# A change to a kernel

A Trainium2 kernel in raw Bass. Each change is traced through the code before it is run; then its result is given, and at the end why.

## The inputs

From the reference program:

~~~python
D_MODEL = 1024
BATCH = 1
SEQ = 1024
DEPTH = 2
DEC_BATCH = 8
DEC_SEQ = 8
PAST_LEN = 8192
PAGE_SIZE = 128
N_MIXERS = 2
N_RET_LAYERS = (DEPTH + 1) // 2
N_SSM_LAYERS = DEPTH // 2
RET_HEADS = 4
RET_DK = D_MODEL // RET_HEADS
RET_DV = 2 * RET_DK
RET_VW = RET_HEADS * RET_DV
RET_IN = 2 * RET_HEADS * RET_DK + 2 * RET_VW
SSM_DINNER = 2 * D_MODEL
SSM_HEADDIM = 64
SSM_HEADS = SSM_DINNER // SSM_HEADDIM
SSM_GROUPS = 8
SSM_DSTATE = 128
SSM_CONV = 4
SSM_CONVDIM = SSM_DINNER + 2 * SSM_GROUPS * SSM_DSTATE
SSM_IN = 2 * SSM_DINNER + 2 * SSM_GROUPS * SSM_DSTATE + SSM_HEADS
CHUNK = 128
ROPE_BASE = 10000.0
EPS = 1e-6
kernel_name = "retnet_mamba2_interleaved_decode_step"
_drawn_inputs = setup_inputs
def setup_inputs(seed: int = 0) -> dict:
    key = jax.random.key(seed)
    ks = jax.random.split(key, 24)
    nr, ns = N_RET_LAYERS, N_SSM_LAYERS
    f32 = jnp.float32
    dt0 = jnp.exp(jax.random.uniform(ks[17], (ns, SSM_HEADS), f32) * (math.log(0.1) - math.log(0.001)) + math.log(0.001))
    return {
        "x_prompt": jax.random.normal(ks[0], (BATCH, SEQ, D_MODEL), f32),
        "x_sample": jax.random.normal(ks[1], (DEC_BATCH, DEC_SEQ, D_MODEL), f32),
        "state_ret": 0.1 * jax.random.normal(ks[2], (nr, DEC_BATCH, RET_HEADS, RET_DK, RET_DV), f32),
        "state_ssm": 0.1 * jax.random.normal(ks[3], (ns, DEC_BATCH, SSM_HEADS, SSM_DSTATE, SSM_HEADDIM), f32),
        "state_conv": jax.random.normal(ks[4], (ns, DEC_BATCH, SSM_CONV - 1, SSM_CONVDIM), f32),
        "ret_norm": 1.0 + 0.02 * jax.random.normal(ks[5], (nr, D_MODEL), f32),
        "ret_w_in": jax.random.normal(ks[6], (nr, D_MODEL, RET_IN), f32) * D_MODEL ** -0.5,
        "ret_head_norm": 1.0 + 0.02 * jax.random.normal(ks[7], (nr, RET_VW), f32),
        "ret_w_out": jax.random.normal(ks[8], (nr, RET_VW, D_MODEL), f32) * RET_VW ** -0.5,
        "ssm_norm": 1.0 + 0.02 * jax.random.normal(ks[9], (ns, D_MODEL), f32),
        "ssm_w_in": jax.random.normal(ks[10], (ns, D_MODEL, SSM_IN), f32) * D_MODEL ** -0.5,
        "ssm_conv_w": jax.random.normal(ks[11], (ns, SSM_CONV, SSM_CONVDIM), f32) * SSM_CONV ** -0.5,
        "ssm_conv_b": 0.01 * jax.random.normal(ks[12], (ns, SSM_CONVDIM), f32),
        "ssm_dt_bias": dt0 + jnp.log(-jnp.expm1(-dt0)),
        "ssm_a_log": jnp.log(jax.random.uniform(ks[13], (ns, SSM_HEADS), f32, 1.0, 16.0)),
        "ssm_d": 1.0 + 0.02 * jax.random.normal(ks[14], (ns, SSM_HEADS), f32),
        "ssm_gate_norm": 1.0 + 0.02 * jax.random.normal(ks[15], (ns, SSM_DINNER), f32),
        "ssm_w_out": jax.random.normal(ks[16], (ns, SSM_DINNER, D_MODEL), f32) * SSM_DINNER ** -0.5,
        "final_norm": 1.0 + 0.02 * jax.random.normal(ks[18], (D_MODEL,), f32),
    }
def setup_inputs(seed=0):
    import zlib
    import numpy as np
    out = dict(_drawn_inputs(seed))
    spreads = {}
    factors = {'ret_head_norm': 3.385,
     'ssm_conv_b': 3.686,
     'ssm_d': 7.986,
     'ssm_gate_norm': 4.233,
     'final_norm': 2.895}
    for name, (base, spread) in spreads.items():
        noise = np.random.default_rng([zlib.crc32(name.encode()), seed]).standard_normal(out[name].shape)
        drawn = base * np.exp(spread * noise) if base else spread * noise
        out[name] = __import__('jax').numpy.asarray(drawn.astype(out[name].dtype))
    for name, factor in factors.items():
        out[name] = (out[name] * factor).astype(out[name].dtype)
    return out
~~~

## The kernel

This version passes the check below. Parts that the changes do not touch are left out, as marked.

~~~python
import numpy as np
import concourse.bass as bass
from concourse import mybir
from contextlib import ExitStack
F32 = mybir.dt.float32
F32R = mybir.dt.float32r
ALU = mybir.AluOpType
ACT = mybir.ActivationFunctionType
P = 128
D = 1024
SEQ = 1024
DB, DS = 8, 8
# ... lines 13 to 19 left out
RH, RDK, RDV = 4, 256, 512
RIN = 2 * RH * RDK + 2 * RH * RDV
INNER = 2 * D
KI = INNER // P
SG, SHG, SDS, SHD = 8, 4, 128, 64
# ... lines 25 to 33 left out
B = 8
# ... lines 35 to 77 left out
def held(eng, sem, value, passed):
    eng.wait_ge(sem, value)
    eng.sem_inc(passed, 1)
def phase_heads(nc, sb, ps, sem, A, qk_out, vg_out, first_loads):
# ... lines 82 to 99 left out
    with ExitStack() as ctx:
# ... lines 101 to 127 left out
        bank = ps(ctx, "p1ps", [P, 8, BANK])
# ... lines 129 to 165 left out
        with nc.Block() as block:
# ... lines 167 to 330 left out
            def _(act):
# ... lines 332 to 345 left out
                def roots(t):
                    w = TILES[t][2]
                    dma_wait(act, x_in[t], 2 if TILES[t][0] * HT + TILES[t][1] < SEQ < TILES[t][0] * HT + TILES[t][1] + w else 1)
                    m = ms[0:w, t:t + 1]
                    nc.scalar.activation(junk[0:w, 0:D], xin[0:w, t % XB, :], ACT.Square, accum_out=m).then_inc(squared, 1)
                    act.wait_ge(squared, t + 1)
                    nc.scalar.activation(m, m, ACT.Ln, bias=eps[0:w, 0:1], scale=1.0 / D).then_inc(log, 1)
                    act.wait_ge(log, t + 1)
                    nc.scalar.activation(m, m, ACT.Exp, scale=-0.5).then_inc(root, 1)
# ... lines 355 to 399 left out
                for t in range(NT + 1):
                    if t < NT:
                        roots(t)
# ... lines 403 to 631 left out
def phase_retention(nc, sb, ps, sem, A, O, qk_in, vg_in, g_dram, ss_dram, weights, spare, first_loads, next_tile, stale):
# ... lines 633 to 635 left out
    with ExitStack() as ctx:
# ... lines 637 to 645 left out
        S = sb(ctx, "r_S", [P, NK, RDV], F32)
# ... lines 647 to 673 left out
        (rows_out, zeroed, paired, samples_in, gates_in, S_out, k_t, v_t, sc_mm, k_ev, v_ev, sc_ev, q_dec, q_hi, q_own,
         y_mm, squared, sq_half, sq_sum, gated, ss_mm, ss_ev, st_mm, st_add, s_high, s_low, cr_mm, cr_ev, k_own, halves,
         sb_mm, sb_add, v_high, k_high) = (sem("r_" + n) for n in (
             "rows_out", "zeroed", "paired", "samples_in", "gates_in", "S_out", "k_t", "v_t", "sc_mm", "k_ev", "v_ev",
             "sc_ev", "q_dec", "q_hi", "q_own", "y_mm", "squared", "sq_half", "sq_sum", "gated", "ss_mm", "ss_ev", "st_mm",
             "st_add", "s_high", "s_low", "cr_mm", "cr_ev", "k_own", "halves", "sb_mm", "sb_add", "v_high",
# ... lines 680 to 705 left out
        with nc.Block() as block:
            @block.sync
            def _(sp):
# ... lines 709 to 724 left out
                def load_state(x):
                    wait(sp, sb_add, x - 1)
# ... lines 727 to 751 left out
                for t in range(STEPS):
# ... lines 753 to 767 left out
                    if t == STEPS - 3:
# ... lines 769 to 771 left out
                        next_tile.load(sp)
# ... lines 773 to 781 left out
                for i in range(3):
                    n = RH * (1 if i == 2 else NCH // 2)
                    next_tile.unfinished += [(g_out[i], 16 * n), (ss_out[i], 16 * n)]
                next_tile.unfinished += [(state_out[1], 16 * STEPS // 2)]
            @block.tensor
            def _(pe):
# ... lines 788 to 821 left out
                def sample(x):
# ... lines 823 to 838 left out
                    wait(pe, sb_add, x)
# ... lines 840 to 909 left out
            def _(act):
# ... lines 911 to 967 left out
                def store_sample(x):
                    act.wait_ge(sb_add, x + 1)
# ... lines 970 to 1014 left out
                next_tile.roots(act)
# ... lines 1016 to 1061 left out
            def _(dve):
# ... lines 1063 to 1080 left out
                def sample_state(x):
                    dve.wait_ge(sb_mm, x + 1)
                    if x >= 2:
                        dma_wait(dve, state_out[x % 2], x // 2)
                    nc.vector.scalar_tensor_tensor(s_out[:, x % 2, :, :], s_in[:, x % 2, :, :], rcol[:, x // NCH, 3:4],
                                                   sb_ps[:, :, :], ALU.mult, ALU.add).then_inc(sb_add, 1)
# ... lines 1087 to 1115 left out
                next_tile.constants(dve)
# ... lines 1117 to 1119 left out
                for t in range(STEPS):
                    h, c = divmod(t, NCH)
                    if t >= 2:
                        sample_state(t - 2)
# ... lines 1124 to 1142 left out
                sample_state(STEPS - 2)
                state_low(STEPS - 1)
                next_tile.scale_all(dve)
                sample_state(STEPS - 1)
                gate_samples(RH - 1)
def phase_ssd(nc, sb, ps, sem, A, O, block0, xn_dram, last_group, params, rows_dram, dtail, lnb, etot, etot_s, g_dram, ss_dram, weights, next_tile, stale):
# ... lines 1149 to 1158 left out
    with ExitStack() as ctx:
# ... lines 1160 to 1205 left out
        bank = ps(ctx, "s_ps", [P, 6, BANK])
# ... lines 1207 to 1215 left out
        names = ("in0", "in1", "in2", "in3", "ins", "sin0", "sin1", "stored0", "stored1", "S_stored", "turned", "tok", "vt",
                 "sc_mm", "dif", "dec", "sc", "y_mm", "er", "part", "yd", "gated", "sq", "sq_sum", "ss_mm", "ss_ev",
                 "g_out0", "g_out1", "g_out2", "ss_out0", "ss_out1", "ss_out2", "st_mm", "st_dec", "st_add", "sb_mm", "s_mid",
                 "sb_add", "b_own", "b_high", "b_low", "v_high", "v_low",
# ... lines 1220 to 1225 left out
        early, consts, passed, zeroed = sem("s_early"), sem("s_consts"), sem("s_passed"), sem("s_zeroed")
# ... lines 1227 to 1267 left out
        def store_sample(eng, g, c):
            held(eng, q["sb_add"], 8 * g + c + 1 + B, passed)
# ... lines 1270 to 1277 left out
        with nc.Block() as block:
            @block.sync
            def _(sp):
# ... lines 1281 to 1285 left out
                    sp.dma_start(dst, src.unsqueeze(0).to_broadcast([P, SHG, width(c)])).then_inc(s, 16)
                def load_chunk(g, c, used):
                    held(sp, q["gated"], used + B, passed)
                    load_sums(g, c, cr[:, c % SL, :, :], q[f"in{c % SL}"])
                def load_samples(g):
                    held(sp, q["er"], 8 * (g - 1) + 2 + B, passed)
                    held(sp, q["dif"], prep(g - 1, NCH) + 1 + B, passed)
                    load_sums(g, NCH, crws[:, :, :], q["ins"])
                def load_state(g, c, used):
                    held(sp, q["s_mid"], used + B, passed)
                    held(sp, q["sb_mm"], used + B, passed)
                    src = A["state_ssm"][0, c, bass.ds(g * SHG, SHG), :, :]
                    sp.dma_start(s_in[:, c % 2, :, :], src.rearrange("h n p -> n h p")).then_inc(q[f"sin{c % 2}"], 16)
                def store_gated(g, c):
                    held(sp, q["gated"], 9 * g + c + 1 + B, passed)
                    dst = (g_dram[1] if c == NCH else g_dram[0][c])[:, bass.ds(g * (W // P), W // P), :]
                    sp.dma_start(dst, gn[:, slot(c), :, 0:width(c)]
                                 ).then_inc(q[f"g_out{slot(c)}"], 16)
                def store_sums(g, c):
                    held(sp, q["ss_ev"], 9 * g + c + 1 + B, passed)
                    sp.dma_start(ss_dram[bass.ds(g, 1), cols(c)], ssr[:, slot(c), 0:width(c)]
                                 ).then_inc(q[f"ss_out{slot(c)}"], 16)
                def group(g, first=False, more=True, beyond=True):
                    for c in range(NCH):
                        if more and c in (0, 1, 2, 4):
                            load_weights(g + 1, 5 if c == 4 else c + 2)
                        elif more and beyond and c in (5, 6):
                            load_weights(g + 2, c - 5)
                        if c == 0 and not first:
                            store_gated(g - 1, NCH)
                            store_sums(g - 1, NCH - 1)
                            store_sums(g - 1, NCH)
                        if c + SL < NCH or more:
                            load_chunk(g + (c + SL) // NCH, (c + SL) % NCH, 9 * g + c + 1)
                        if c == NCH - 1 and not more:
                            sp.wait_ge(tails_taken, NCH)
                            sp.dma_start(O["conv_prompt"][0, 0, :, :], tail_rows[0:TAP - 1, :]).then_inc(tails_stored, 16)
                            sp.dma_start(O["conv_sample"][0, :, :, :].rearrange("b w c -> (b w) c"),
                                         tail_rows[TAP - 1:CTAIL, :]).then_inc(tails_stored, 16)
                            store_state(sp, g)
                        store_gated(g, c)
                        if c:
                            store_sums(g, c - 1)
                        if c == 1 and more:
                            load_samples(g + 1)
                        if not more:
                            if c == 0:
                                sp.wait_ge(q["p_mm"], NU * SG + B)
                                for x in range(2, NCH):
                                    sp.dma_start(s_in_last[:, x - 2, :, :], A["state_ssm"][0, x, g * SHG:(g + 1) * SHG, :, :
                                                                                           ].rearrange("h n p -> n h p")).then_inc(last_in, 16)
                                sp.wait_ge(q["fin"], NT6 * SG + B)
                                sp.wait_ge(q["tails"], CT + B)
                                weights.load_gain(sp)
                            if c == 3:
                                n = 16 * (NCH // 2 * (SG - 1) + 1) + B
# ... lines 1342 to 1348 stand in the diff
                for done, n in block0.unfinished:
                    dma_wait(sp, done, n)
                block0.load_x(sp, 2)
                for dst, src in ((crows[0:TAP, :], A["ssm_conv_w"][0, :, :]), (crows[TAP:TAP + 1, :], A["ssm_conv_b"]),
                                 (crows[TAP + 1:CROWS, :], A["state_conv"][0, :, :, :].rearrange("b w c -> (b w) c"))):
                    sp.dma_start(dst, src).then_inc(c_in, 16)
                sp.dma_start(ident[:, :], A["ident"]).then_inc(c_in, 16)
                block0.load_x(sp, 3)
                sp.dma_start(draw[:, :, :], A["ssm_w_in"][0, :, SIN - H:SIN].rearrange("(k p) n -> p k n", p=P)
                             ).then_inc(d_loaded, 16)
                for dst, src in ((dbias, A["ssm_dt_bias"]), (alog, A["ssm_a_log"])):
                    sp.dma_start(dst[:, :], src.rearrange("a h -> h a"), allow_slow_non_contiguous=True).then_inc(d_loaded, 16)
                for dst, name in ((ones, "ones"), (upto, "upto"), (upto_s, "upto_s"), (same_s, "same_s"), (dseq, "seqcol")):
                    sp.dma_start(dst[:, :], A[name]).then_inc(d_loaded, 16)
                load_weights(0, 2)
                load_weights(0, 3)
                sp.dma_start(least[:, :], A["least"]).then_inc(early, 16)
                d_v = A["ssm_d"][0, :].rearrange("(t i) -> i t", i=P // SHD)
                for i in range(P // SHD):
                    sp.dma_start(dcol[i * SHD:(i + 1) * SHD, :], d_v[i:i + 1, :].to_broadcast([SHD, KI]),
                                 allow_slow_non_contiguous=True).then_inc(consts, 16)
                for dst, name in ((least_s, "least_s"), (seqcol, "seqcol_four")):
                    sp.dma_start(dst[:], A[name]).then_inc(consts, 16)
                load_state(0, 0, 0)
                load_state(0, 1, 0)
                load_weights(0, 4)
                load_weights(0, 5)
                sp.wait_ge(trd, 9)
                sp.dma_start(rows_dram, rows[:, :]).then_inc(rows_out, 16)
                dma_wait(sp, rows_out, 1)
                for c in range(SL):
                    load_chunk(0, c, 0)
                load_weights(1, 0)
                load_weights(1, 1)
                steps_over(sp)
                load_sums(0, NCH, crws[:, :, :], q["ins"])
                for x in stale:
                    sp.sem_clear(x)
                group(0, first=True)
                with sp.Fori(0, 2) as i:
                    group(2 * i + 1)
                    group(2 * i + 2)
                group(5)
                group(6, beyond=False)
                group(7, more=False)
                store_sample(sp, SG - 1, NCH - 1)
                store_gated(SG - 1, NCH)
                store_sums(SG - 1, NCH - 1)
                store_sums(SG - 1, NCH)
                for i in range(3):
                    n = 16 * SG * (1 if i == 2 else NCH // 2) + B
                    next_tile.unfinished += [(q[f"g_out{i}"], n), (q[f"ss_out{i}"], n)]
            @block.tensor
            def _(pe):
                for n in own_counts:
                    pe.sem_inc(q[n], B)
                def unit(G, S, order=None):
                    j, b = S // BLK, S % BLK
                    n = S if order is None else order
                    if b == 0:
                        held(pe, q["w_lo"], NT6 * G + j + 1 + B, passed)
                    held(pe, q["p_ev"], NU * G + n - 1 + B, passed)
                    passes = ((whi, hi), (whi, lo), (wlo, hi))
                    for k in range(KD):
                        if order is not None and j == 0 and k % (KD // 2) == 0:
                            pe.wait_ge(x_low, 2 * b + k // (KD // 2) + 1)
                        for i, (wt, x) in enumerate(passes):
                            last = nc.tensor.matmul(pr_ps[:, n % 2, 0:TB], wt[:, j % 2, k, :], x[:, k, b * TB:(b + 1) * TB],
                                                    start=(k == 0 and i == 0), stop=(k == KD - 1 and i == 2))
                    last.then_inc(q["p_mm"], 1)
                def turn(g, c, par):
                    n, r = prep(g, c), width(c)
                    held(pe, q["tok"], n + B, passed)
                    nc.tensor.transpose(t_ps[0:r, 0:P], zb[par][:, 0, cols(c)], ident[:, :])
                    for k in range(NX):
                        last = nc.tensor.transpose(t_ps[0:r, P + k * P:2 * P + k * P], zb[par][:, XS + k, cols(c)], ident[:, :])
                    last.then_inc(q["turned"], 1)
                def scores(g, c, par):
                    n, r = prep(g, c), width(c)
                    held(pe, q["sc"], n + B, passed)
                    nc.tensor.matmul(sc_ps[0:r, 0:r], zb[par][:, 0, cols(c)], zb[par][:, 1, cols(c)], start=True, stop=True
                                     ).then_inc(q["sc_mm"], 1)
                def squares(g, c, wide=SHD):
                    n, r = 9 * g + c, width(c)
                    pe.wait_ge(q["sq_sum"], n + 1 + B)
                    pe.wait_ge(q["ss_ev"], n + B)
                    nc.tensor.matmul(ss_ps[0:wide, 0:r], ones[:, 0:wide], sq[:, 0, 0:r], start=True, stop=True
                                     ).then_inc(q["ss_mm"], 1)
# ... lines 1437 to 1449 stand in the diff
                def outputs(x, weights, r):
                    for h in range(SHG):
                        half = slice((h % 2) * SHD, (h % 2 + 1) * SHD)
                        last = nc.tensor.matmul(y_ps[half, h // 2, 0:r], x[:, h * SHD:(h + 1) * SHD], weights[:, h, :],
                                                start=True, stop=True)
                    last.then_inc(q["y_mm"], 1)
                def group(g, par, first=False, more=True):
                    for c in range(NCH):
                        following = c + 1 < NCH or more
                        g1, c1 = after(g, c)
                        par1 = par if c + 1 < NCH else 1 - par
                        s, n = c % 2, 9 * g + c
                        if following:
                            if c1 == 0:
                                held(pe, q["fin"], NT6 * g1 + ZS + B, passed)
                            turn(g1, c1, par1)
                        if more:
                            unit(g + 1, 3 * c)
                        if c:
                            pe.wait_ge(q["yd"], n + B)
                            pe.wait_ge(q["st_add"], 8 * g + c + B)
                            for k in range(NX):
                                nc.tensor.matmul(x_ps[:, k, :], S_now[:, (c - 1) % 2, 2 * k:2 * k + 2, :].rearrange(
                                    "p h n -> p (h n)"), zb[par][:, 1, cols(c)], start=True, stop=True)
                        pe.wait_ge(q["vt"], prep(g, c) + 1 + B)
                        pe.wait_ge(q["st_add"], 8 * g + c + B)
                        nc.tensor.matmul(st_ps[:, 0:W], btok[:, s, :], vt[:, s, :, :].rearrange("p h n -> p (h n)"),
                                         start=True, stop=True).then_inc(q["st_mm"], 1)
                        if following:
                            scores(g1, c1, par1)
                        if c == 0 and not first:
                            squares(g - 1, NCH - 1, P)
                        if more:
                            unit(g + 1, 3 * c + 1)
                        pe.wait_ge(q["sc"], prep(g, c) + 1 + B)
                        pe.wait_ge(q["yd"], n + B)
                        outputs(xtok[:, s, :], dec[:, s, :, :], P)
                        if c:
                            squares(g, c - 1)
                        elif not first:
                            squares(g - 1, NCH)
                        if c == 0:
                            turn(g, NCH, par)
                        if c == 1:
                            held(pe, q["v_low"], g + 1 + B, passed)
                            sample(g, 0, par, more)
                        if more:
                            unit(g + 1, 3 * c + 2)
                        if c == 0:
                            scores(g, NCH, par)
                        else:
                            sample(g, c, par, more)
                        if not more:
                            if c == 0:
                                pe.wait_ge(q["tails"], CT + B)
                                pe.wait_ge(q["p_ev"], NU * SG + B)
                            for x in range(2) if c == 0 else range(c + 1, min(c + 2, NCH)):
# ... lines 1507 to 1583 left out
            def _(act):
# ... lines 1585 to 1662 left out
                        act.wait_ge(q["yd"], 9 * g + c - 1 + B)
                    for i in range(2):
                        rows = slice(i * SHD, (i + 1) * SHD)
                        last = nc.scalar.activation(dst[rows, :, :], src[rows, :, :].rearrange(
                            "p (k i) t -> p i k t", i=2)[:, i, :, :], ACT.Exp)
                    last.then_inc(q["er"], 1)
                def square(g, c):
                    n, r = 9 * g + c, width(c)
                    act.wait_ge(q["gated"], n + 1 + B)
                    act.wait_ge(q["ss_mm"], n + B)
                    nc.scalar.activation(sq[:, :, 0:r], gn[:, slot(c), :, 0:r], ACT.Square).then_inc(q["sq"], 1)
                def take_sums(g, c):
                    r = width(c)
                    act.wait_ge(q["ss_mm"], 9 * g + c + 1 + B)
                    act.wait_ge(q[f"ss_out{slot(c)}"], taken(g, c))
                    nc.scalar.activation(ssr[:, slot(c), 0:r], ss_ps[0:1, 0:r], ACT.Copy).then_inc(q["ss_ev"], 1)
                def own(g, c):
                    act.wait_ge(q["sb_mm"], 8 * g + c - 1 + B)
                    nc.scalar.activation(bm[0:STACK, c % 2, :], bst[0:STACK, c // 4, :], ACT.Copy,
                                         scale=seqcol[0:STACK, c:c + 1]).then_inc(q["b_own"], 1)
                def sample_keys_high(g):
                    act.wait_ge(q["tok"], prep(g, NCH) + 1 + B)
                    for u in range(2):
                        for rows in quarters[0:2]:
                            last = nc.scalar.activation(bst[rows, u, :], btoks[quarters[u], :], ACT.Copy)
                    last.then_inc(q["b_high"], 1)
                def sample_values_high(g):
                    held(act, q["vt"], prep(g, NCH) + 1 + B, passed)
                    for u in range(2):
                        for rows in (quarters[u], quarters[2]):
                            last = nc.scalar.activation(vst[rows, u, :], vts[quarters[u], :, :].rearrange("p h n -> p (h n)"),
                                                        ACT.Copy)
                    last.then_inc(q["v_high"], 1)
                def conv_rows_out(c):
                    act.wait_ge(tails_turned, c + 1)
                    nc.scalar.activation(tail_rows[:, c * BANK:(c + 1) * BANK], pr_ps[0:CTAIL, c % 2, :], ACT.Copy).then_inc(tails_taken, 1)
                def group(g, par, first=False, more=True, beyond=True):
                    for c in range(NCH):
                        following = c + 1 < NCH or more
                        g1, c1 = after(g, c)
                        if c == 1:
                            held(act, q["b_low"], g + 1 + B, passed)
                            own(g, 0)
                        if c:
                            own(g, c)
                        if following:
                            by_tokens(g1, c1)
                        if more:
                            project(g + 1, 3 * c, 1 - par, beyond)
                        if following:
                            decay(g1, c1, dec[:, c1 % 2, :, :])
                            if c1:
                                exp_sums(g1, c1, er[:, c1 % 2, :, :], cr[:, c1 % SL, :, :])
                        if c and not more:
                            if c == 1:
                                nc.scalar.preload_act_table_set("natural_log_exp_and_others")
                                conv_rows_out(0)
# ... lines 1720 to 1725 stand in the diff
                        if more:
                            project(g + 1, 3 * c + 1, 1 - par, beyond)
                        if c:
                            take_sums(g, c - 1)
                            if c > 1:
                                store_sample(act, g, c - 1)
                        elif not first:
                            take_sums(g - 1, NCH)
                        if c == 0:
                            by_tokens(g, NCH)
                        if more:
                            project(g + 1, 3 * c + 2, 1 - par, beyond)
                        square(g, c)
                        if c == 1:
                            store_sample(act, g, 0)
                        if c == 0:
                            decay(g, NCH, decs)
                            exp_sums(g, NCH, ers, crws)
                            sample_keys_high(g)
                            sample_values_high(g)
# ... lines 1746 to 1753 stand in the diff
                        ks = slice(i * KD // 2, (i + 1) * KD // 2)
                        nc.scalar.activation(hi[:, ks, b * TB:(b + 1) * TB], xraw[b][:, ks, :], ACT.Copy).then_inc(x_high, 1)
                def conv_rows():
                    for i in range(2):
                        act.wait_ge(c_turned, i + 1)
                        src = tk[:, i, 0:per * CROWS].rearrange("p (k r) -> p k r", r=CROWS)
                        dst = params[:, i * per:(i + 1) * per, :]
                        nc.scalar.activation(dst[:, :, 0:TAP + 1], src[:, :, 0:TAP + 1], ACT.Copy, scale=0.5).then_inc(c_taken, 1)
                        nc.scalar.activation(dst[:, :, TAP + 1:], src[:, :, TAP + 1:], ACT.Copy).then_inc(c_taken, 1)
                def step_weights():
                    dma_wait(act, d_loaded, 8)
                    nc.scalar.activation(dhi[:, :, :], draw[:, :, :], ACT.Copy).then_inc(d_high, 1)
                    nc.scalar.activation(nega[:, :], alog[:, :], ACT.Exp).then_inc(step, 1)
                def softplus(i):
                    if i == 0:
                        act.wait_ge(mm, 1)
                        nc.scalar.activation(y[:, :].rearrange("p (b t) -> p b t", b=BLK), dt_ps[0:H, :, 0:TB], ACT.Identity,
                                             bias=dbias[:, 0:1]).then_inc(step, 1)
                        act.wait_ge(step, 2)
                        nc.scalar.activation(e[:, :], y[:, :], ACT.Abs).then_inc(step, 1)
                    else:
                        act.wait_ge(step, 3)
                        nc.scalar.activation(e[:, :], e[:, :], ACT.Exp, scale=-1.0).then_inc(step, 1)
                        act.wait_ge(step, 4)
                        nc.scalar.activation(e[:, :], e[:, :], ACT.Ln, bias=1.0).then_inc(step, 1)
                def step_exponents():
                    act.wait_ge(trd, 8)
                    nc.scalar.activation(dtail[:, :, :], dtail[:, :, :], ACT.Exp).then_inc(step, 1)
                    nc.scalar.activation(etot[:, :, :], tot_ps[:, 0:NCH * H].rearrange("p (c h) -> p c h", h=H),
                                         ACT.Exp).then_inc(step, 1)
                    act.wait_ge(clamped, 1)
                    nc.scalar.activation(lnb[:, 0:NCH, :], lnb[:, 0:NCH, :], ACT.Ln)
                    nc.scalar.activation(lnb[0:NS, NCH, :], lnb[0:NS, NCH, :], ACT.Ln).then_inc(step, 1)
                def sample_exponents():
                    act.wait_ge(sums, 4)
                    nc.scalar.activation(etot_s[:, :, :], tot_ps[:, 256:512].rearrange("p (b h) -> p b h", h=H),
                                         ACT.Exp).then_inc(step, 1)
                nc.scalar.preload_act_table_set("natural_log_exp_and_others")
                weights_high(0, 1)
                block_high(1)
                act.wait_ge(zeroed, 2)
                for i in range(EARLY):
                    S = early_unit(i)
                    evacuate(0, S, 0, i)
                    if i in (1, 3):
                        block_high(2 + i // 2)
                    if i == 5:
                        conv_rows()
                        step_weights()
                    if S % BLK == BLK - 1:
                        first_tap(0, S // BLK, 0, i + 1)
                weights_high(0, 2)
                weights_high(0, 3)
                softplus(0)
                for S in range(EARLY, NU):
                    if S == EARLY + 1:
# ... lines 1810 to 1840 left out
            def _(pool):
# ... lines 1842 to 1884 left out
                def group(g, par, first=False, more=True):
                    for c in range(NCH):
# ... lines 1887 to 1908 left out
                        held(pool, q["sb_add"], 8 * g + c + B, passed)
# ... lines 1910 to 1941 left out
            def _(dve):
# ... lines 1943 to 1997 left out
                    nc.vector.tensor_tensor(dst[0:r, :, :], dst[0:r, :, :], sc_ps[0:r, 0:r].unsqueeze(1).to_broadcast([r, SHG, r]),
                                            ALU.mult).then_inc(q["sc"], 1)
                def outputs(g, c, par):
                    n, r = 9 * g + c, width(c)
                    dve.wait_ge(q["y_mm"], n + 1 + B)
                    if c:
                        crossed, by = (xs_ps, ers) if c == NCH else (x_ps, er[:, c % 2, :, :])
                        dve.wait_ge(q["er"], 8 * g + (2 if c == NCH else c if c < 2 else c + 1) + B)
                        nc.vector.tensor_tensor(yc[:, :, 0:r], crossed[:, :, 0:r], by[:, :, 0:r], ALU.mult).then_inc(q["part"], 1)
                        dve.wait_ge(q["part"], 16 * g + 2 * c - 1 + B)
                    dve.wait_ge(q["gated"], n + B)
                    for k in range(NX):
                        last = nc.vector.scalar_tensor_tensor(
                            yd[:, k, 0:r], zb[par][:, XS + k, cols(c)], dcol[:, bass.ds(g * NX + k, 1)],
                            yc[:, k, 0:r] if c else y_ps[:, k, 0:r], ALU.mult, ALU.add)
                    if c:
                        last.then_inc(q["part"], 1)
                        dve.wait_ge(q["part"], 16 * g + 2 * c + B)
                        last = nc.vector.tensor_tensor(yd[:, :, 0:r], yd[:, :, 0:r], y_ps[:, :, 0:r], ALU.add)
                    last.then_inc(q["yd"], 1)
                def sample_keys_low(g):
                    held(dve, q["b_high"], g + 1 + B, passed)
                    held(dve, q["b_own"], 8 * g + B, passed)
                    for u, rows in enumerate(quarters[0:2]):
                        last = nc.vector.tensor_tensor(bst[quarters[2], u, :], btoks[rows, :], bst[rows, u, :], ALU.subtract)
                    last.then_inc(q["b_low"], 1)
                def sample_values_low(g):
                    held(dve, q["v_high"], g + 1 + B, passed)
                    for u, rows in enumerate(quarters[0:2]):
                        last = nc.vector.tensor_tensor(vst[quarters[1 - u], u, :], vts[rows, :, :].rearrange("p h n -> p (h n)"),
                                                       vst[rows, u, :], ALU.subtract)
                    last.then_inc(q["v_low"], 1)
                def sample_state(g, c):
                    s = c % 2
                    dve.wait_ge(q["sb_mm"], 8 * g + c + 1 + B)
                    dve.wait_ge(q["s_mid"], 8 * g + c + 1 + B)
                    dve.wait_ge(q[f"stored{s}"], 16 * (4 * g + c // 2) + B)
                    nc.vector.tensor_tensor(s_out[:, s, :, :], s_mid[:, :, :],
                                            sb_ps[:, 0:W].rearrange("p (h n) -> p h n", h=SHG), ALU.add).then_inc(q["sb_add"], 1)
                def group(g, par, more=True, beyond=True):
                    for c in range(NCH):
                        following = c + 1 < NCH or more
                        g1, c1 = after(g, c)
                        if following:
                            chunk_mask(g1, c1)
                        if more:
                            project(g + 1, 3 * c, 1 - par, beyond)
                        dve.wait_ge(q["st_mm"], 8 * g + c + 1 + B)
                        add = st_ps[:, 0:W].rearrange("p (h n) -> p h n", h=SHG)
                        if c == 0:
                            nc.vector.tensor_copy(S_now[:, 0, :, :], add).then_inc(q["st_add"], 1)
                        else:
                            dve.wait_ge(q["st_dec"], 7 * g + c + B)
                            if c == 1:
                                dve.wait_ge(q["S_stored"], 16 * g + B)
                            nc.vector.tensor_tensor(S_now[:, c % 2, :, :], S_dec[:, :, :], add, ALU.add).then_inc(q["st_add"], 1)
                            if c > 1:
# ... lines 2055 to 2069 stand in the diff
                            mask(g, NCH, crws, decs, least_s[:, :])
                            decay_scores(g, NCH, decs)
                        if c + 1 < NCH and more:
                            project(g + 1, 3 * c + 2, 1 - par, beyond)
                        if c == 0:
                            sample_keys_low(g)
                            sample_values_low(g)
                    sample_state(g, NCH - 1)
                    outputs(g, NCH, par)
                    if not more:
                        next_tile.scale_all(dve)
                    if more:
                        project(g + 1, NU - 1, 1 - par, beyond)
                def block_low(b):
                    for i in range(2):
                        dve.wait_ge(x_high, 2 * b + i + 1)
                        v = (slice(None), slice(i * KD // 2, (i + 1) * KD // 2))
                        at = v + (slice(b * TB, (b + 1) * TB),)
                        nc.vector.tensor_tensor(lo[at], xraw[b][v], hi[at], ALU.subtract).then_inc(x_low, 1)
                def step_weights():
                    dve.wait_ge(d_high, 1)
                    nc.vector.tensor_tensor(dlo[:, :, :], draw[:, :, :], dhi[:, :, :], ALU.subtract).then_inc(d_low, 1)
                def step_sizes():
                    dve.wait_ge(step, 5)
                    nc.vector.scalar_tensor_tensor(e[:, :], y[:, :], 0.0, e[:, :], ALU.max, ALU.add).then_inc(trd, 1)
                    dve.wait_ge(trd, 1)
                    nc.vector.tensor_scalar(y[:, :], e[:, :], nega[:, 0:1], -1.0, ALU.mult, ALU.mult).then_inc(trd, 1)
                def steps_by_tokens():
                    for i, dst in enumerate((dt_tok, la)):
                        dve.wait_ge(tr, i + 1)
                        src = tk[:, i, 0:NT * H].rearrange("p (c h) -> p c h", h=H)
                        nc.vector.tensor_copy(dst[:, 0:NCH, :], src[:, 0:NCH, :])
                        nc.vector.tensor_copy(dst[0:NS, NCH, :], src[0:NS, NCH, :]).then_inc(trd, 1)
                    dve.wait_ge(trd, 4)
                    nc.vector.tensor_tensor(lam[:, :, :], dseq[:, :].unsqueeze(2).to_broadcast([NS, DB, H]),
                                            la[0:NS, NCH, :].unsqueeze(1).to_broadcast([NS, DB, H]), ALU.mult).then_inc(trd, 1)
                def running_sums():
                    dve.wait_ge(sums, 1)
                    nc.vector.tensor_copy(cum[:, 0:NCH, :], c_ps[:, 0:NCH * H].rearrange("p (c h) -> p c h", h=H))
                    nc.vector.tensor_copy(cum[0:NS, NCH, :], c_ps[0:NS, NCH * H:NT * H]).then_inc(trd, 1)
                    dve.wait_ge(trd, 6)
                    dve.wait_ge(sums, 2)
                    nc.vector.memset(dtail[:, NCH, :], 0.0).then_inc(trd, 1)
                    nc.vector.tensor_tensor(dtail[:, 0:NCH, :], tot_ps[:, 0:NCH * H].rearrange("p (c h) -> p c h", h=H),
                                            cum[:, 0:NCH, :], ALU.subtract)
                    dve.wait_ge(trd, 7)
                    nc.vector.tensor_tensor(dtail[0:NS, NCH, :], c_ps[0:NS, 320:320 + H], cum[0:NS, NCH, :],
                                            ALU.subtract).then_inc(trd, 1)
                    nc.vector.tensor_scalar(lnb[:, 0:NCH, :], dt_tok[:, 0:NCH, :], 1e-37, None, ALU.max)
                    nc.vector.tensor_scalar(lnb[0:NS, NCH, :], dt_tok[0:NS, NCH, :], 1e-37, None, ALU.max).then_inc(clamped, 1)
                    dve.wait_ge(sums, 3)
                    nc.vector.tensor_copy(rows[:, 0:SEQ], dt_ps[0:H, 0:2, :].rearrange("h a n -> h (a n)"))
                    nc.vector.tensor_copy(rows[:, SEQ:T], dt_ps[0:H, 2, 0:NS]).then_inc(trd, 1)
                def step_factors():
                    dve.wait_ge(step, 6)
                    nc.vector.tensor_tensor(dtail[:, 0:NCH, :], dtail[:, 0:NCH, :], dt_tok[:, 0:NCH, :], ALU.mult)
                    nc.vector.tensor_tensor(dtail[0:NS, NCH, :], dtail[0:NS, NCH, :], dt_tok[0:NS, NCH, :], ALU.mult)
# ... lines 2127 to 2130 left out
                next_tile.constants(dve)
# ... lines 2132 to 2267 left out
def first_tile_of(nc, sb, tag, NG, scale, eps, eps_g, g_dram, ss_dram, before_it=None):
# ... lines 2269 to 2289 left out
    def roots(act):
        act.wait_ge(ready, 2)
        dma_wait(act, ss_in, 1)
        for i in range(PARTS):
            v = ri[:, 0, i * n:(i + 1) * n, :]
            nc.scalar.activation(v, v, ACT.Ln, bias=eps_g[:, 0:1], scale=scale).then_inc(g_log, 1)
            act.wait_ge(g_log, i + 1)
            nc.scalar.activation(v, v, ACT.Exp, scale=-0.5).then_inc(g_root, 1)
# ... lines 2298 to 2307 left out
    first.load, first.constants, first.roots, first.scale_all = load, constants, roots, scale_all
# ... lines 2309 to 2621 left out
def program(nc, A, O):
    with ExitStack() as top:
# ... lines 2624 to 2651 left out
        with ExitStack() as c:
# ... lines 2653 to 2662 left out
            next_tile = first_tile_of(nc, sb, "p2", RH, 4.0 / RDV, eps, eps_g, g1_dram, ss1_dram,
                                      before_it=1536 + first_loads.words - 4 * (2 * NK + 2 * NV) * P)
            phase_retention(nc, sb, ps, sem, A, O, qk_dram, vg_dram, g1_dram, ss1_dram, weights, whi[:, KI - 2:KI, :],
                            first_loads, next_tile, before)
            release(before)
            before = [x for x in finished() if x not in weights.sems]
            in_use.extend(weights.sems + next_tile.sems)
            phase_mix(nc, sb, ps, sem, "p2", A, whi, wlo, RH, 4.0 / RDV, eps, eps_g, g1_dram, ss1_dram,
                      tokens(A["x_prompt"], A["x_sample"]), A["ssm_norm"][0, :], before, h_dram=h1_dram, turned_dram=xn_dram,
                      first=next_tile, weights=weights, late=4, late_low=4, block_next=block0)
        release(before)
        rows_dram = scratch("sums", (SHEADS, T))
        with ExitStack() as keep:
# ... lines 2676 to 2684 left out
            next_tile = first_tile_of(nc, sb, "p4", SG, 1.0 / (INNER // SG), eps, eps_g, g2_dram, ss2_dram)
# ... lines 2686 to 2688 left out
            with ExitStack() as c:
# ... lines 2690 to 2696 left out
                with ExitStack() as c1:
                    sb(c1, "room_rest", [P, 2 * KD * T + 6 * KD * P + 3 * CINW + zw - 2 * KI * D], F32)
                    phase_ssd(nc, sb, ps, sem, A, O, block0, xn_dram, last_group, params, rows_dram, *steps, g2_dram, ss2_dram, weights, next_tile, before)
                release(before)
                phase_mix(nc, sb, ps, sem, "p4", A, whi, wlo, SG, 1.0 / (INNER // SG), eps, eps_g, g2_dram, ss2_dram,
                          lambda t: h1_dram[P * t:min(P * t + P, T), :], A["final_norm"], [],
                          y=tokens(O["y_prompt"], O["y_sample"]), first=next_tile, weights=weights, late=LATE4, late_low=KI)
# ... lines 2704 to 2716 left out
~~~

## The check

Each version is built for the chip and then run in the instruction-level simulator with its race detector on. The run must end, and the outputs must be finite and agree with the reference within bounds. A version can fail by a data race, a semaphore race, a deadlock, NaN or inf, wrong values, a read of memory that it has not written, or a refusal by the build. The simulator fills memory that was never written with NaN and refuses most reads of bytes that still belong to an earlier tile.

## Change 1, to the kernel above

~~~diff
--- before.py
+++ after.py
@@ -1342,7 +1342,7 @@
                                 sp.wait_ge(q["g_out0"], n)
                                 sp.wait_ge(q["ss_out0"], n)
                                 next_tile.load(sp)
-                            for k in range(3 * c, min(3 * c + 3, KI)):
+                            for k in range(2 * c, 2 * c + 2):
                                 weights.load(sp, k)
                         if more:
                             load_state(g + (c + 2) // NCH, (c + 2) % NCH, 8 * g + c + 1)
@@ -1437,13 +1437,13 @@
                 def sample(g, c, par, more):
                     s = c % 2
                     state = state_arrived(pe, g, c, more)
-                    held(pe, q["sb_add"], 8 * g + c + B, passed)
                     if c == 0:
                         pe.wait_ge(q["yd"], 9 * g + B)
                     own = slice(SEQ + c * OWN, SEQ + (c + 1) * OWN)
                     for k in range(NX):
                         nc.tensor.matmul(xs_ps[:, k, c * OWN:(c + 1) * OWN], state[:, 2 * k:2 * k + 2, :].rearrange(
                             "p h n -> p (h n)"), zb[par][:, 1, own], start=True, stop=True)
+                    held(pe, q["sb_add"], 8 * g + c + B, passed)
                     held(pe, q["b_own"], 8 * g + c + 1 + B, passed)
                     nc.tensor.matmul(sb_ps[:, 0:W], bm[0:STACK, s, :], vst[0:STACK, c // 4, :],
                                      start=True, stop=True).then_inc(q["sb_mm"], 1)
@@ -1720,6 +1720,8 @@
                             conv_rows_out(c)
                             if c <= KI - LATE4:
                                 weights.high(act, c - 1)
+                            else:
+                                next_tile.roots(act)
                         if c == 0 and not first:
                             square(g - 1, NCH)
                             take_sums(g - 1, NCH - 1)
@@ -1746,8 +1748,6 @@
                     if more:
                         store_sample(act, g, NCH - 1)
                         store_state(act, g)
-                    else:
-                        next_tile.roots(act)
                 def block_high(b):
                     dma_wait(act, x_in[b], 1)
                     for i in range(2):
@@ -2055,15 +2055,13 @@
                                 sample_state(g, c - 1)
                         if following and more:
                             decay_scores(g1, c1, dec[:, c1 % 2, :, :])
-                        if c == 1 and more:
+                        if c == 1:
                             sample_state(g, 0)
                         if more:
                             project(g + 1, 3 * c + 1, 1 - par, beyond)
                         outputs(g, c, par)
                         if following and not more:
                             decay_scores(g1, c1, dec[:, c1 % 2, :, :])
-                        if c == 1 and not more:
-                            sample_state(g, 0)
                         if c == 0:
                             held(dve, q["ins"], 16 * (g + 1) + B, passed)
                             dve.wait_ge(q["y_mm"], 9 * g + B)
~~~

### Trace

1. Hunks in order.
 - sync, last group: `weights.load` takes k = 2c, 2c+1.
 - tensor, `sample`: the wait on `sb_add` moves below the `xs_ps` matmuls.
 - scalar, last group: `next_tile.roots` becomes an `else` of `c <= KI - LATE4`, and its old call goes.
 - vector, last group, c = 1: `sample_state(g, 0)` moves ahead of `outputs(g, 1, par)`.

2. Weight loads. KI = 2048/128 = 16. The old trips gave 0-2, 3-5, ..., 15; the new give 0,1 at c = 0, 6,7 at c = 3 and 14,15 at c = 7. Each k is still loaded once and in order. `weights.high(act, c - 1)` needs k = 0 at c = 1 (loaded at sync c = 0), k = 2 at c = 3 (sync c = 1) and k = 5 at c = 6 (sync c = 2). Does sync c = 2 need a later scalar trip? `store_sums(g, 1)` waits `ss_ev` 9g+2, raised by `take_sums(g, 1)` in scalar c = 2. No cycle.

3. Roots. LATE4 is left out. With LATE4 = 10 the `else` runs at c = 7 alone; another value could run it twice or never, and the printed lines do not say. At c = 7 it needs `ss_in`, from `next_tile.load(sp)` at sync c = 3, behind `g_out0` and `ss_out0` at 16*29+8, which are chunk 0 stores. These need only early scalar trips. The Ln/Exp set was preloaded at c = 1, and `conv_rows_out(7)` precedes the call, so sync's `tails_taken` is not held up by it.

4. Early `sample_state(7, 0)`. It waits `sb_mm` 57+8. Does the tensor engine reach `sample(7, 0)` without vector `outputs(7, 1)`? It needs `sc` for chunk 1 (vector c = 0), `yd` 64+8 (vector `outputs(7, 0)`), `v_low` (vector c = 0), `b_own` 57+8 (scalar c = 1, after `b_low`). All precede it. `s_mid` comes from left-out lines; no cycle is shown.

5. Moved wait. In the last group at c = 1, `sample(g, 0, ...)` is followed at once by `sample(g, 1, ...)`. The first raises `sb_mm`; vector then reads `sb_ps[:, 0:W]` in `sample_state(g, 0)`. Formerly `xs_ps` for c = 1 waited for `sb_add` 8g+1, the end of that read. Now `xs_ps[:, k, 8:16]` is written after `state_arrived` alone. The bytes differ, so the question is whether the banks do. The Trainium skill's PSUM page makes any same-bank, same-quadrant access by two engines at the same time a collision, even on other columns.

6. The view definitions are left out, but the room is countable. `bank` has 6 banks; `pr_ps` is indexed as two more of the core's eight. In `group`, eight areas share the six: `t_ps` (384 columns), `sc_ps` (128), `st_ps`, `sb_ps`, `x_ps`, `y_ps` (256 each), `ss_ps`, `xs_ps` (128 each). `x_ps` and `y_ps` fit one bank: both are written after `yd`, and vector reads both after `y_mm`.

7. Which bank can hold `xs_ps` in the passing code?
 - `ss_ps`: scalar reads it after `squares(g, 0)` while `sample` writes; no `ss_ev` wait lies between.
 - `y_ps`: `outputs` is followed by `sample` without a new `yd` wait; with x and y it is also 640 columns, over 512.
 - `t_ps`, `sc_ps`, `st_ps`: at c = 0 of the next group, tensor's `turn`, `scores` and `st_mm` do not wait for `yd` 9(g+1), so vector may still be reading `xs_ps` in `outputs(g, NCH)`.
 - `sb_ps`: 256+128 columns fit, and `if c == 0: pe.wait_ge(q["yd"], 9 * g + B)` plus the old leading `sb_add` wait give exactly the guards such sharing needs.

8. Could `xs_ps` own a bank? Then `ss_ps` would need a partner. Tensor writes to `st_ps`, `sc_ps`, `t_ps` and `y_ps` have no wait for `ss_ev`, and `b_own` is raised before `take_sums` in a scalar trip, so `sb_ps` fails too. `st_ps` with `sb_ps` fails at `sample(g, 0)` in c = 1, which nothing orders after vector's read of the chunk 1 `st_ps`. With x/y paired, t, sc, st, sb and ss fill six, leaving `xs_ps` beside `sb_ps`.

9. So `xs_ps` writes for c overlap vector's read of `sb_ps` for c-1 in one bank, in every group. Tensor's `sb_mm` increment releases vector and tensor proceeds to `xs_ps`; the moved `held` now guards only the `sb_ps` matmul. In group 0 the `unit` between the samples at c = 1 orders nothing against `sb_add`.

10. Ranking: the bank conflict is met first, in group 0 at c = 1. LATE4 and the left-out pool order are lesser, unproved risks. The forecast is a PSUM bank race between the tensor write of `xs_ps` and the vector read of `sb_ps`; the placement is inferred by elimination, so some chance of a pass remains.

Verdict before the run: it fails with a data race (chance of passing: 27 in 100).

### Result

The version failed with a data race.

~~~text
PsumBankConflict: PSUM bank conflict (core 0): PE WRITE(s_ps) and the earlier DVE READ(s_ps) both use PSUM bank 6, partitions 0-31, and nothing orders them: the earlier instruction is DVE instruction #989 and engine PE is only synchronized with DVE instructions through #983.
Prior Instruction I-24887 : DVE TensorTensor wait:S[s_stored0]>=8 out=[dt.float32@s_sout_set:[[512, 128], [1, 256]]] in=[dt.float32@s_smid_set:[[256, 128], [1, 256]], dt.float32@s_ps_set+2048:[[3072, 128], [1, 256]]] op=AluOpType.add  update:S[s_sb_add]++1
Current Instruction I-14441 :  PE Matmult out=[dt.float32@s_ps_set+2312:[[3072, 128], [1, 8]]] in=[dt.float32@p3zb0_set+2147:[[6690, 128], [1, 8]], dt.float32@s_sin_set+256:[[512, 128], [1, 128]]] start_tensor_calc=True stop_tensor_calc=True tile_size=(128, 128) tile_position=(0, 0) 
~~~

## Trying a fix

Steps 9 and 10 found it: DVE's `s_ps_set+2048` is `sb_ps`, and PE's `+2312`, 8 columns wide, is `xs_ps` for c = 1, in the same 512-column bank. `s_stored0>=8` marks group 0. The `sb_add` wait must again precede both writes; an `sb_ps` wait alone is too late.

~~~diff
--- before.py
+++ after.py
@@ -1438,4 +1438,5 @@
                     s = c % 2
                     state = state_arrived(pe, g, c, more)
+                    held(pe, q["sb_add"], 8 * g + c + B, passed)
                     if c == 0:
                         pe.wait_ge(q["yd"], 9 * g + B)
@@ -1444,5 +1445,4 @@
                         nc.tensor.matmul(xs_ps[:, k, c * OWN:(c + 1) * OWN], state[:, 2 * k:2 * k + 2, :].rearrange(
                             "p h n -> p (h n)"), zb[par][:, 1, own], start=True, stop=True)
-                    held(pe, q["sb_add"], 8 * g + c + B, passed)
                     held(pe, q["b_own"], 8 * g + c + 1 + B, passed)
                     nc.tensor.matmul(sb_ps[:, 0:W], bm[0:STACK, s, :], vst[0:STACK, c // 4, :],
~~~

With the wait back in front, `xs_ps` for c is written only after the `sb_ps` read of c - 1, and the number of `passed` increments stays the same. The weight pacing and the early `sample_state(7, 0)` remain and close no cycle in printed lines. What could still show is a second fault: `LATE4` may make `roots` run more than once, and the pool order of the last group is left out. A pass is the likelier outcome. Chance of passing: 80 in 100.

The patched version passed the check.

The run confirms that the restored order removes the conflict and that no second fault shows in the simulator; the patched version was not run on a chip. It is a cure, and it gives up the overlap of the `xs_ps` matmuls with the previous add. "must again precede both writes" is too strong for c = 0, where `yd` at 9g already covers that add. The other three parts of the change, four hunks of the diff, passed together, none tested alone.

## Why change 1 failed

The Trainium skill's PSUM page decides it: the hardware does not arbitrate between engines in one bank and quadrant, raises `PSUM_COLLISION`, and colliding reads mostly return wrong data. A chip is harmed whenever the two accesses overlap; that overlap was not run on a chip. Before the change, the leading `held` on `sb_add` protected c = 1 to 7, and the `yd` wait also covered c = 0.

The trace in hindsight. Steps 5 to 9 decided it, step 9 naming the pair and the place. The bank placement was inferred because the view definitions are left out; the message's two offsets now settle it. The elimination was not exhaustive: `t_ps` with `sc_ps` totals 384+128 = 512 columns and was never tested as a pair, so step 8's "fill six" stood partly on assumption. Step 9's claim that `unit` orders nothing rested on the unseen source of `p_ev`; the message, with PE synchronized only through #983, agrees with it. Step 3 tried LATE4 = 10 only as a case and left its value open, and step 4 left `s_mid` open. The patched version keeps the new weight loads, roots call and `sample_state` position, so none of these fails the check.

To carry over. When a semaphore wait is moved below a PSUM write, check which other views lie in that write's bank and quadrants and which other engines read or write them, because the wait may protect a neighbour's columns as well as the matmul it seems to belong to.
